# Memory cross-attention in both layers: scores and value products moved to split float32r operands, with their scratch placed in existing tiles

A Trainium2 kernel in Tile, reviewed for correctness before it was run.

## The reference

~~~python
import math
import jax, jax.numpy as jnp
from jax import lax
import numpy as np
D_MODEL = 2048
BATCH = 1
SEQ = 256
DEPTH = 2
N_A_LAYERS = DEPTH // 2
N_B_LAYERS = DEPTH - N_A_LAYERS
MEM_LEN = 256
MEM_HEADS = 4
MEM_HEAD_DIM = 128
MEM_WIDTH = MEM_HEADS * MEM_HEAD_DIM
MIX_WIDTH = D_MODEL
POOL_WIDTH = MIX_WIDTH - MEM_WIDTH
POOL_WINDOWS = (2, 4, 8, 16)
N_POOL_GROUPS = len(POOL_WINDOWS)
POOL_GROUP = POOL_WIDTH // N_POOL_GROUPS
DIFF_HEAD_DIM = 64
DIFF_V_DIM = 2 * DIFF_HEAD_DIM
DIFF_HEADS = POOL_WIDTH // DIFF_V_DIM
DIFF_QK_WIDTH = DIFF_HEADS * DIFF_HEAD_DIM
DIFF_V_WIDTH = DIFF_HEADS * DIFF_V_DIM
KV_WIDTH = 2 * DIFF_QK_WIDTH + DIFF_V_WIDTH
ROPE_THETA = 500000.0
ROPE_DIM = DIFF_HEAD_DIM // 4
D_FF = 4 * D_MODEL
Q_BLOCK = 128
EPS = 1e-6
NEG_INF = -1e30
kernel_name = 'yoco_pool_diffattn_memory_hybrid'
def rms_norm(x, g):
    xf = x.astype(jnp.float32)
    y = xf * lax.rsqrt(jnp.mean(xf * xf, axis=-1, keepdims=True) + EPS)
    return (y * g.astype(jnp.float32)).astype(x.dtype)
def rope_tables(seq):
    pos = jnp.arange(seq, dtype=jnp.float32)
    inv = ROPE_THETA ** (-(jnp.arange(ROPE_DIM // 2, dtype=jnp.float32) * 2.0) / ROPE_DIM)
    ang = pos[:, None] * inv[None, :]
    return jnp.cos(ang), jnp.sin(ang)
def partial_rope(t, cos, sin):
    half = ROPE_DIM // 2
    c = cos[None, :, None, :].astype(t.dtype)
    s = sin[None, :, None, :].astype(t.dtype)
    r1, r2, rest = t[..., :half], t[..., half:ROPE_DIM], t[..., ROPE_DIM:]
    return jnp.concatenate([r1 * c - r2 * s, r1 * s + r2 * c, rest], axis=-1)
def causal_multiscale_pool(u):
    B, S, _ = u.shape
    groups = u.astype(jnp.float32).reshape(B, S, N_POOL_GROUPS, POOL_GROUP)
    csum = jnp.cumsum(groups, axis=1)
    t = jnp.arange(S)
    outs = []
    for g, w in enumerate(POOL_WINDOWS):
        cg = csum[:, :, g]
        lag = jnp.pad(cg, ((0, 0), (w, 0), (0, 0)))[:, :S]
        count = jnp.minimum(t + 1, w).astype(jnp.float32)[None, :, None]
        outs.append((cg - lag) / count)
    mean = jnp.stack(outs, axis=2)
    return (mean - groups).astype(u.dtype)
def memory_cross_attention(q, mem, mem_norm_g, w_mem_kv, mq_g, mk_g):
    B, S, _ = q.shape
    M = mem.shape[1]
    mkv = rms_norm(mem, mem_norm_g) @ w_mem_kv
    k = mkv[..., :MEM_WIDTH].reshape(B, M, MEM_HEADS, MEM_HEAD_DIM)
    v = mkv[..., MEM_WIDTH:].reshape(B, M, MEM_HEADS, MEM_HEAD_DIM)
    q = rms_norm(q.reshape(B, S, MEM_HEADS, MEM_HEAD_DIM), mq_g)
    k = rms_norm(k, mk_g)
    s = jnp.einsum('bqhd,bkhd->bhqk', q, k).astype(jnp.float32) * (MEM_HEAD_DIM ** -0.5)
    p = jax.nn.softmax(s, axis=-1).astype(v.dtype)
    o = jnp.einsum('bhqk,bkhd->bqhd', p, v)
    return o.reshape(B, S, MEM_WIDTH)
def differential_attention(q1, q2, k1, k2, v, lam):
    B, S, H, dk = q1.shape
    dv = v.shape[-1]
    nb = S // Q_BLOCK
    scale = dk ** -0.5
    key_pos = jnp.arange(S)
    def blockify(t):
        return t.reshape(B, nb, Q_BLOCK, H, dk).transpose(1, 0, 2, 3, 4)
    def one_block(args):
        q1b, q2b, start = args
        q_pos = start + jnp.arange(Q_BLOCK)
        mask = key_pos[None, :] <= q_pos[:, None]
        def probs(qb, k):
            s = jnp.einsum('bqhd,bkhd->bhqk', qb, k).astype(jnp.float32) * scale
            return jax.nn.softmax(jnp.where(mask, s, NEG_INF), axis=-1)
        a = probs(q1b, k1) - lam * probs(q2b, k2)
        return jnp.einsum('bhqk,bkhd->bqhd', a.astype(v.dtype), v)
    starts = jnp.arange(nb) * Q_BLOCK
    out = lax.map(one_block, (blockify(q1), blockify(q2), starts))
    return out.transpose(1, 0, 2, 3, 4).reshape(B, S, H, dv)
def shared_kv(x, kv_norm, w_kv, k_norm, cos, sin):
    B, S, _ = x.shape
    kv = rms_norm(x, kv_norm) @ w_kv
    k1 = kv[..., :DIFF_QK_WIDTH].reshape(B, S, DIFF_HEADS, DIFF_HEAD_DIM)
    k2 = kv[..., DIFF_QK_WIDTH:2 * DIFF_QK_WIDTH].reshape(B, S, DIFF_HEADS, DIFF_HEAD_DIM)
    v = kv[..., 2 * DIFF_QK_WIDTH:].reshape(B, S, DIFF_HEADS, DIFF_V_DIM)
    k1 = partial_rope(rms_norm(k1, k_norm), cos, sin)
    k2 = partial_rope(rms_norm(k2, k_norm), cos, sin)
    return k1, k2, v
def squared_relu_mlp(h, w1, w2):
    z = jax.nn.relu(h @ w1)
    return (z * z) @ w2
def setup_inputs(seed: int = 0) -> dict:
    key = jax.random.key(seed)
    ks = jax.random.split(key, 20)
    f32 = jnp.float32
    def nrm(k, shape, scale):
        return jax.random.normal(k, shape, f32) * scale
    def gain(k, shape, noise=0.02):
        return 1.0 + noise * jax.random.normal(k, shape, f32)
    return {
        'x': nrm(ks[0], (BATCH, SEQ, D_MODEL), 1.0),
        'mem': nrm(ks[1], (BATCH, MEM_LEN, D_MODEL), 1.0),
        'mix_norm': gain(ks[2], (DEPTH, D_MODEL)),
        'w_in': nrm(ks[3], (DEPTH, D_MODEL, MIX_WIDTH), D_MODEL ** -0.5),
        'w_out': nrm(ks[4], (DEPTH, MIX_WIDTH, D_MODEL), 0.5 * MIX_WIDTH ** -0.5),
        'mem_norm': gain(ks[5], (DEPTH, D_MODEL)),
        'w_mem_kv': nrm(ks[6], (DEPTH, D_MODEL, 2 * MEM_WIDTH), D_MODEL ** -0.5),
        'mem_q_norm': gain(ks[7], (DEPTH, MEM_HEAD_DIM)),
        'mem_k_norm': gain(ks[8], (DEPTH, MEM_HEAD_DIM)),
        'ffn_norm': gain(ks[9], (DEPTH, D_MODEL)),
        'w_ff1': nrm(ks[10], (DEPTH, D_MODEL, D_FF), D_MODEL ** -0.5),
        'w_ff2': nrm(ks[11], (DEPTH, D_FF, D_MODEL), 0.5 * D_FF ** -0.5),
        'pool_w': nrm(ks[12], (N_A_LAYERS, N_POOL_GROUPS, POOL_GROUP, POOL_GROUP), POOL_GROUP ** -0.5),
        'pool_scale': gain(ks[13], (N_A_LAYERS, POOL_WIDTH), 0.1),
        'kv_norm': gain(ks[14], (D_MODEL,)),
        'w_kv': nrm(ks[15], (D_MODEL, KV_WIDTH), D_MODEL ** -0.5),
        'k_norm': gain(ks[16], (DIFF_HEAD_DIM,)),
        'q_norm': gain(ks[17], (N_B_LAYERS, DIFF_HEAD_DIM)),
        'diff_lambda': nrm(ks[18], (N_B_LAYERS, 4, DIFF_HEAD_DIM), 0.1),
        'subln_norm': gain(ks[19], (N_B_LAYERS, DIFF_V_DIM)),
    }
def reference(x, mem, mix_norm, w_in, w_out, mem_norm, w_mem_kv, mem_q_norm, mem_k_norm,
              ffn_norm, w_ff1, w_ff2, pool_w, pool_scale, kv_norm, w_kv, k_norm, q_norm,
              diff_lambda, subln_norm):
    B, S, _ = x.shape
    cos, sin = rope_tables(S)
    sk1 = sk2 = sv = None
    for i in range(DEPTH):
        if i == N_A_LAYERS:
            sk1, sk2, sv = shared_kv(x, kv_norm, w_kv, k_norm, cos, sin)
        u = rms_norm(x, mix_norm[i]) @ w_in[i]
        if i < N_A_LAYERS:
            a = i
            pooled = causal_multiscale_pool(u[..., :POOL_WIDTH])
            token_out = jnp.einsum('bsgc,gcd->bsgd', pooled, pool_w[a]).reshape(B, S, POOL_WIDTH) * pool_scale[a]
            mem_q = u[..., POOL_WIDTH:]
        else:
            b = i - N_A_LAYERS
            lam_init = 0.8 - 0.6 * math.exp(-0.3 * i)
            q1 = u[..., :DIFF_QK_WIDTH].reshape(B, S, DIFF_HEADS, DIFF_HEAD_DIM)
            q2 = u[..., DIFF_QK_WIDTH:2 * DIFF_QK_WIDTH].reshape(B, S, DIFF_HEADS, DIFF_HEAD_DIM)
            q1 = partial_rope(rms_norm(q1, q_norm[b]), cos, sin)
            q2 = partial_rope(rms_norm(q2, q_norm[b]), cos, sin)
            lq = diff_lambda[b].astype(jnp.float32)
            lam = jnp.exp(jnp.sum(lq[0] * lq[1])) - jnp.exp(jnp.sum(lq[2] * lq[3])) + lam_init
            o = differential_attention(q1, q2, sk1, sk2, sv, lam)
            token_out = (rms_norm(o, subln_norm[b]) * (1.0 - lam_init)).reshape(B, S, DIFF_V_WIDTH)
            mem_q = u[..., 2 * DIFF_QK_WIDTH:]
        mem_out = memory_cross_attention(mem_q, mem, mem_norm[i], w_mem_kv[i], mem_q_norm[i], mem_k_norm[i])
        x = x + jnp.concatenate([token_out, mem_out], axis=-1) @ w_out[i]
        x = x + squared_relu_mlp(rms_norm(x, ffn_norm[i]), w_ff1[i], w_ff2[i])
    return x
_drawn_inputs = setup_inputs
def setup_inputs(seed=0):
    import zlib
    import numpy as np
    out = dict(_drawn_inputs(seed))
    spreads = {}
    factors = {'mix_norm': 6.318,
     'mem_norm': 8.0,
     'mem_q_norm': 8.0,
     'mem_k_norm': 8.0,
     'ffn_norm': 3.539,
     'kv_norm': 8.0,
     'k_norm': 8.0,
     'q_norm': 8.0,
     'subln_norm': 8.0}
    for name, (base, spread) in spreads.items():
        noise = np.random.default_rng([zlib.crc32(name.encode()), seed]).standard_normal(out[name].shape)
        drawn = base * np.exp(spread * noise) if base else spread * noise
        out[name] = __import__('jax').numpy.asarray(drawn.astype(out[name].dtype))
    for name, factor in factors.items():
        out[name] = (out[name] * factor).astype(out[name].dtype)
    return out
~~~

## The kernel before

This version passed the check below.

Parts that the change does not touch are left out, as marked.

~~~python
import math
from contextlib import ExitStack
import numpy as np
import concourse.bass as bass
import concourse.tile as tile
from concourse import mybir
from concourse._compat import with_exitstack
F32 = mybir.dt.float32
F32R = mybir.dt.float32r
BF16 = mybir.dt.bfloat16
AF = mybir.ActivationFunctionType
ALU = mybir.AluOpType
AX = mybir.AxisListType
PSUM = bass.MemoryType.PSUM
P = 128
T = 256
NK = 16
HEADS = 12
EPS = 1e-6
LAM_INIT = 0.8 - 0.6 * math.exp(-0.3)
NH = 725
NBLK = 5796
SLOTS, AHEAD, LOADS, KOFF, RAWS = 6, 3, 3, 2, 4
CN = 0.5 ** (1.0 / 3.0)
LNC = math.log(CN)
G_MIX, G_MEM, G_FFN, G_KV = 0, 32, 64, 96
G_PS, G_MQ, G_MK, G_QN, G_KN, G_SUB = 112, 124, 126, 128, 129, 130
G_QR, G_KR = 131, 163
NPAR = 195
C_ID, C_MASK, C_COS, C_SIN, C_INV = 0, 128, 256, 288, 320
NCST = 336
NLAM = 256
WIN = (2, 4, 8, 16)
# ... lines 34 to 79 left out
class Feed:
    def __init__(self, tc, wst, wpool, rows, plan, dry):
# ... lines 82 to 90 left out
        if not dry:
            self.hi = wpool.tile([P, SLOTS * 512], F32R, name="hi_ring")
            self.lo = wpool.tile([P, SLOTS * 512], F32R, name="lo_ring")
            self.busy = [False] * SLOTS
            self.at = 0
    def load(self, upto):
        while self.lp < min(upto, len(self.plan.loads)):
# ... lines 98 to 100 left out
            if r[0] == "N":
                n = min(1024, (self.plan.npos - 8 * r[1]) * P)
                t = self.wpool.tile([P, 1024], F32, tag="raw", bufs=RAWS, name=f"raw{h}")
            elif r[2] and r[1] % 32 > 29:
                t = self.spare[r[1] % 2]
            else:
                t = self.rows.tile([P, 1024], F32, tag="rows", bufs=3, name=f"slab{h}")
# ... lines 108 to 113 left out
    def _slots(self, n):
# ... lines 115 to 120 left out
        return a
    def _split(self, job, src, n):
        a = self._slots(n)
        if a is None:
# ... lines 125 to 130 left out
    def _prepare(self, p):
# ... lines 132 to 147 left out
        if p[0] in "KL":
            one = add(t1, ra[:, 0:512], rb[:, 0:512])
            if self.gate:
                self.tc.add_manual_dep(
# ... lines 152 to 222 left out
def program(ctx, tc, plan, dry, xT, memT, par, lam, cst, wst, yT):
    nc = tc.nc
    cp = ctx.enter_context(tc.tile_pool(name="cp", bufs=1))
    sp = ctx.enter_context(tc.tile_pool(name="sp", bufs=1))
    wp = ctx.enter_context(tc.tile_pool(name="wp", bufs=1))
    tp = ctx.enter_context(tc.tile_pool(name="tp", bufs=1))
    pp = ctx.enter_context(tc.tile_pool(name="pp", bufs=1, space=PSUM))
# ... lines 230 to 243 left out
    def vt(name):
        return tp.tile([P, T], F32, tag="v", bufs=6, name=name)
    def mmt(name):
        return pp.tile([P, 512], F32, tag="mm", bufs=3, name=name)
    def stt(out, a, s, b, op0, op1, **kw):
        nc.vector.scalar_tensor_tensor(out=out, in0=a, scalar=s, in1=b, op0=op0, op1=op1, **kw)
    param = cp.tile([P, NPAR], F32, name="param")
    const = cp.tile([P, NCST], F32, name="const")
    memraw = sp.tile([P, NK, T], F32, tag="S1", name="memraw")
    resid = cp.tile([P, NK, T], F32, name="resid")
# ... lines 254 to 269 left out
    ones_d = cp.tile([P, P], F32, name="ones_d")
    ones_h = cp.tile([P, 2], F32, name="ones_h")
    eps = cp.tile([P, 1], F32, name="eps")
    lnc = cp.tile([P, 1], F32, name="lnc")
# ... lines 274 to 277 left out
    warm = pp.tile([P, P], F32, tag="st", bufs=1, name="warm")
    for _ in range(13):
        nc.tensor.matmul(warm, ones_d, ones_d, start=True, stop=True)
    def gcol(c):
        return param[:, c : c + 1]
    def rsqrt(out, mean):
# ... lines 284 to 292 left out
    def rsqrt_cols(out, v):
        n = v.shape[-1]
        w = [tp.tile([P, 16], F32, tag="w8", bufs=8, name="rc")[:, :n] for _ in range(4)]
# ... lines 296 to 300 left out
    def stat(name):
        return pp.tile([P, T], F32, tag="st", bufs=1, name=name)
    def split_gain(dst, src, g):
        nc.scalar.activation(dst[:, 0:T], src, AF.Copy, scale=g)
        stt(dst[:, T : 2 * T], src, g, dst[:, 0:T].bitcast(F32), ALU.mult, ALU.subtract)
    def split_plain(dst, src):
        nc.scalar.copy(dst[:, 0:T], src)
        nc.vector.tensor_sub(dst[:, T : 2 * T], src, dst[:, 0:T].bitcast(F32))
    def a_part(ps, w, l, n, ks, xs, first=True, last=True, between=None):
        ks = list(ks)
        i = 0
# ... lines 312 to 351 left out
    def rstd_from(name):
        st = stat("st_" + name)
        nc.tensor.matmul(st, ones_d, acc[name], start=True, stop=True)
        r = cp.tile([P, T], F32, tag="r_" + name, name="r_" + name)
        rsqrt(r, st)
        return r
    def columns(name):
# ... lines 359 to 364 left out
        v = tp.tile([P, 2], F32, tag="m2", bufs=12, name="cv")
        nc.vector.tensor_scalar_add(v, st[:, 0:4].rearrange("p (a b) -> p a b", b=2)[:, :, 0], EPS)
        col = cp.tile([P, 2], F32, tag="c_" + name, name="c_" + name)
        rsqrt_cols(col, v)
        col2 = cp.tile([P, 2], F32, tag="d_" + name, name="d_" + name)
        nc.vector.tensor_mul(col2, col, col)
        return col, col2
    def key_rows(ps, cols, d):
        n = 512 // d
        raw = tp.tile([P, 2, 512], F32, tag="rows", bufs=3, name="krow")
        v = tp.tile([P, 2, n], F32, tag="w16", bufs=6, name="kv")
        for t in range(2):
            nc.scalar.activation(raw[:, t, :], ps[t], AF.Copy, scale=cols[0][:, t : t + 1])
            sq = tp.tile([P, 512], F32, tag="rowsq", bufs=1, name="ksq")
# ... lines 379 to 384 left out
        y = tp.tile([P, 2 * n], F32, tag="w16", bufs=6, name="ky")
        rsqrt_cols(y, v)
        for t in range(2):
            rows = raw[:, t, :].rearrange("p (h d) -> p h d", d=d)
            yb = y[:, t * n : t * n + n].unsqueeze(2).to_broadcast([P, n, d])
            nc.vector.tensor_mul(rows, rows, yb)
        return raw
    def query_rows(ps, cols, d):
        raw = tp.tile([P, 2, 512], F32, tag="rows", bufs=3, name="qrow")
        n = 512 // d
        v = tp.tile([P, 2 * n], F32, tag="w16", bufs=6, name="qv")
        for t in range(2):
            nc.scalar.copy(raw[:, t, :], ps[t])
            sq = tp.tile([P, 512], F32, tag="rowsq", bufs=1, name="qsq")
            nc.scalar.activation(sq, raw[:, t, :], AF.Square, scale=d ** -0.5)
            nc.vector.tensor_reduce(
                out=v[:, n * t : n * t + n], in_=sq.rearrange("p (h d) -> p h d", d=d),
                axis=AX.X, op=ALU.add,
            )
            nc.vector.tensor_scalar(
                out=v[:, n * t : n * t + n], in0=v[:, n * t : n * t + n],
                scalar1=cols[1][:, t : t + 1], scalar2=EPS, op0=ALU.mult, op1=ALU.add,
            )
        return raw, v
    def query_scale(v, cols):
        n = v.shape[-1] // 2
        y = tp.tile([P, 2 * n], F32, tag="y16", bufs=3, name="qy")
        rsqrt_cols(y, v)
        for t in range(2):
            nc.vector.tensor_scalar_mul(
                y[:, n * t : n * t + n], y[:, n * t : n * t + n], cols[0][:, t : t + 1]
            )
        return y
    def rope(raw, tabs):
        for t in range(2):
            rows = raw[:, t, :].rearrange("p (h d) -> p h d", d=64)
            c, s = (x[:, 16 * t : 16 * t + 16].unsqueeze(1) for x in tabs)
            a = tp.tile([P, 8, 16], F32, tag="rope_a", bufs=2, name="ra")
            b = tp.tile([P, 8, 16], F32, tag="rope_b", bufs=2, name="rb")
# ... lines 424 to 431 left out
    def rope_tables(g, name):
        tabs = []
        for i, c in enumerate((C_COS, C_SIN)):
            t = cp.tile([P, 32], F32, name=f"{name}{i}")
            gb = param[:, g + 16 * i : g + 16 * i + 16].unsqueeze(1).to_broadcast([P, 2, 16])
            nc.vector.tensor_mul(
                t.rearrange("p (a b) -> p a b", a=2),
                const[:, c : c + 32].rearrange("p (a b) -> p a b", a=2), gb,
            )
            tabs.append(t)
        return tabs
    def turn_rows(raw, i, dst, g):
        t4 = pp.tile([P, 2, T], F32, tag="t", bufs=1, name="tr")
        for c in range(2):
            for t in range(2):
                nc.tensor.transpose(
                    t4[:, c, t * P : t * P + P], raw[:, t, (i + c) * P : (i + c) * P + P], ident
                )
        nc.scalar.activation(dst, t4, AF.Copy, scale=g)
    def mem_query(src, gq, cols):
        q = vt("mq")
        sq = vt("mq_sq")
        nc.scalar.activation(q, src, AF.Copy, scale=gq)
        nc.scalar.activation(sq, src, AF.Square)
        y = tp.tile([P, 2], F32, tag="m2", bufs=12, name="mq_y")
        def stats():
            st = stat("st_mq")
            for t in range(2):
                nc.tensor.matmul(
                    st[:, 2 * t : 2 * t + 2], sq[:, t * P : t * P + P], ones_h,
                    start=True, stop=True,
                )
            v2 = tp.tile([P, 2], F32, tag="m2", bufs=12, name="mq_v")
            nc.vector.tensor_mul(v2, st[:, 0:4].rearrange("p (a b) -> p a b", b=2)[:, :, 0], cols[1])
            nc.vector.tensor_scalar_add(v2, v2, EPS)
            rsqrt_cols(y, v2)
            nc.vector.tensor_mul(y, y, cols[0])
        at(2, stats)
        return q, y
    def mem_head(q, y, k, v, e, pT, out, lag, pv_lag=6):
        def scores():
            s = pp.tile([P, 2, T], F32, tag="s", bufs=2, name="ms")
            for t in range(2):
                nc.tensor.matmul(s[:, t, :], q[:, t * P : t * P + P], k, start=True, stop=True)
            m = tp.tile([P, 2], F32, tag="m2", bufs=12, name="mm_max")
            nc.vector.tensor_reduce(out=m, in_=s, axis=AX.X, op=ALU.max, negate=True)
            nc.vector.tensor_mul(m, m, y)
            z = tp.tile([P, 2], F32, tag="m2", bufs=12, name="mm_sum")
            for t in range(2):
                nc.scalar.activation(
                    e[:, t, :], s[:, t, :], AF.Exp, bias=m[:, t : t + 1], scale=y[:, t : t + 1],
                    accum_out=z[:, t : t + 1],
                )
            zr = tp.tile([P, 2], F32, tag="m2", bufs=12, name="mm_rec")
            nc.vector.reciprocal(zr, z)
            for t in range(2):
                nc.vector.tensor_scalar_mul(e[:, t, :], e[:, t, :], zr[:, t : t + 1])
        def turn():
            t4 = pp.tile([P, 2, T], F32, tag="t", bufs=1, name="mt")
            for mb in range(2):
                for t in range(2):
                    nc.tensor.transpose(
                        t4[:, mb, t * P : t * P + P], e[:, t, mb * P : mb * P + P], ident
                    )
            nc.scalar.copy(pT, t4)
        def pv():
            o = pp.tile([P, T], F32, tag="o", bufs=1, name="mo")
            for mb in range(2):
                nc.tensor.matmul(o, v(mb), pT[:, mb, :], start=mb == 0, stop=mb == 1)
            nc.scalar.copy(out[:, 0:T], o)
            nc.vector.tensor_sub(out[:, T : 2 * T], o, out[:, 0:T].bitcast(F32))
        at(lag, scores)
        at(lag + 4, turn)
        at(lag + pv_lag, pv)
    def mem_gain(l):
        g = cp.tile([P, 1], F32, tag=f"mqg{l}", name=f"mqg{l}")
        nc.vector.tensor_scalar_mul(g, gcol(G_MQ + l), 128.0 ** -0.5)
        return g
    def add_square(key, src, first, act=False):
        if first:
            acc[key] = tp.tile([P, T], F32, tag="acc", bufs=1, name="acc")
            nc.gpsimd.tensor_mul(acc[key], src, src)
            return
        sq = vt("psq")
        if act:
            nc.scalar.activation(sq, src, AF.Square)
        else:
            nc.gpsimd.tensor_mul(sq, src, src)
        nc.gpsimd.tensor_add(acc[key], acc[key], sq)
    def later_square(n):
        if n == 0:
            acc["x"] = tp.tile([P, T], F32, tag="acc", bufs=1, name="acc")
            nc.scalar.activation(acc["x"], resid[:, 0, :], AF.Square)
            return
        sq = vt("later")
        nc.scalar.activation(sq, resid[:, n, :], AF.Square)
        nc.vector.tensor_add(acc["x"], acc["x"], sq)
    def resid_add(ps, n):
        nc.vector.tensor_add(resid[:, n, :], resid[:, n, :], ps[:, 0:T])
        return nc.vector.tensor_add(resid[:, n, :], resid[:, n, :], ps[:, T : 2 * T])
    def resid_done(n, splits, square=True):
        for dst, g in splits:
            split_gain(dst[:, n, :], resid[:, n, :], gcol(g + n))
        if square:
            add_square("x", resid[:, n, :], n == 0)
    def ffn(l, xs, tags, done):
        z = sp.tile([P, NK, 512], F32R, tag=tags[0], name=f"z{l}")
        sit = sp.tile([P, 8, 1024], F32R, tag=tags[1], name=f"sit{l}")
        room = sp.tile([P, 6144], F32, tag="big", name=f"room{l}")
# ... lines 541 to 548 left out
        def evict(ps):
            x = outs[cnt[0] % 3]
            cnt[0] += 1
            nc.scalar.copy(x, ps)
            return x
        def high(j):
            nc.scalar.copy(z[:, j, 0:T], stage[j % 8])
        def low(j):
            nc.vector.tensor_sub(z[:, j, T : 2 * T], stage[j % 8], z[:, j, 0:T].bitcast(F32))
        def combine(i):
# ... lines 559 to 577 left out
        def up_tile(q, i, ps):
# ... lines 579 to 581 left out
            y = evict(ps)
            def first():
                nc.vector.tensor_add(y[:, 0:T], y[:, 0:T], y[:, T : 2 * T])
                stt(y[:, 0:T], y[:, 0:T], 0.0, r[0], ALU.max, ALU.mult)
            at(1, first)
            at(3, lambda: nc.scalar.activation(stage[i % 8], y[:, 0:T], AF.Square))
            if q == 0 or i > 0:
                convert(i, 3)
        def down_tile(q, n, ps, between=None):
            end = l == 1 and q == 3 and n == 7
            if end:
# ... lines 593 to 604 left out
        def bank():
            return pp.tile([P, 512], F32, tag="st", bufs=1, name="x_bank")
        def product(p, q, i, a, hi, lo):
            ps = banks[p]
            first, last = q == 0 and i == 0, q == 3 and i == 7
# ... lines 610 to 637 left out
        def open_banks():
            tags = (("mm", 3), ("mm", 3), ("mm", 3), ("s", 2), ("s", 2), ("o", 1), ("t", 1))
            for p, (tag, bufs) in enumerate(tags):
                banks.append(pp.tile([P, 512], F32, tag=tag, bufs=bufs, name=f"p{p}"))
        def finish_banks():
            p1, p2, p5, p6, p3, p7, p4 = banks
            low = tp.tile([P, 2, 512], F32, tag="rows", bufs=3, name="c_a")
            upp = tp.tile([P, 2, 512], F32, tag="rows", bufs=3, name="c_b")
# ... lines 646 to 657 left out
            def turn(h):
                c = 8 + 2 * h
                t4 = pp.tile([P, 2, T], F32, tag="t", bufs=1, name="ct")
# ... lines 661 to 668 left out
            for h in range(4):
                at(8 + h, lambda h=h: turn(h))
        groups = ((0,), (1, 2), (3,))
        for i in range(4):
# ... lines 673 to 695 left out
        )
        def last(q=3):
            jobs = [(i, j) for i in range(4, 8) for j in range(4)]
            now_at = []
# ... lines 700 to 706 left out
            def between(n):
                return lambda b: some(ends[n][b // 4]) if b > 0 and b % 4 == 0 else None
            for n in range(8):
                if n < 6:
# ... lines 711 to 713 left out
                ps = bank() if n < 6 else mmt("ff2")
                down_tile(q, n, ps, between(n) if n < 6 else None)
        return last
    big = sp.tile([P, 6144], F32, tag="big", name="big0")
    ups = [big[:, i * 816 : i * 816 + 816].rearrange("p (c t) -> p c t", c=3) for i in range(2)]
    sbs = [
        big[:, 1632 + i * 816 : 1632 + i * 816 + 816].rearrange("p (c t) -> p c t", c=3)
        for i in range(2)
    ]
    mk = big[:, 3264:4288].rearrange("p (h t) -> p h t", h=4)
    ebuf = [
        big[:, 4288 + i * 512 : 4800 + i * 512].rearrange("p (a t) -> p a t", a=2) for i in range(2)
    ]
    pTb = big[:, 5312:5824].rearrange("p (a t) -> p a t", a=2)
    for u in ups:
        nc.vector.memset(u[:, :, 0:16], 0.0)
    mems = sp.tile([P, NK, 512], F32R, tag="S0", name="mems0")
    xs = sp.tile([P, NK, 512], F32R, tag="S2", name="xs0")
    def mem_chunk(k):
        split_gain(mems[:, k, :], memraw[:, k, :], gcol(G_MEM + k))
    def x_chunk(k):
        split_gain(xs[:, k, :], resid[:, k, :], gcol(G_MIX + k))
    def two_squares(key, src, k):
        two = src[:, k : k + 2, :].rearrange("p a t -> p (a t)")
        if k == 0:
            acc[key] = tp.tile([P, 2 * T], F32, tag="acc2", bufs=1, name="acc2")
            nc.scalar.activation(acc[key], two, AF.Square)
            return
        sq = tp.tile([P, 512], F32, tag="rowsq", bufs=1, name="sq2")
        nc.scalar.activation(sq, two, AF.Square)
        nc.vector.tensor_add(acc[key], acc[key], sq)
        if k == NK - 2:
            both, acc[key] = acc[key], tp.tile([P, T], F32, tag="acc", bufs=1, name="acc")
            nc.vector.tensor_add(acc[key], both[:, 0:T], both[:, T : 2 * T])
    mem_chunk(0)
    kps = [mmt("mk0") for _ in range(2)]
    vps = [pp.tile([P, 512], F32, tag="s", bufs=2, name="mv0") for _ in range(2)]
    mem_c = []
    for k in range(NK):
        if k + 1 < NK:
# ... lines 754 to 761 left out
            two_squares("mem", memraw, k - 2)
        if k >= 6:
            x_chunk(k - 6)
        wide_step(kps, ("w_mem_kv", 0, k, 0, 4), mems, k)
        wide_step(vps, ("w_mem_kv", 0, k, 1, 4), mems, k)
    two_squares("mem", memraw, NK - 2)
    mem_c.extend(columns("mem"))
    mrow = key_rows(kps, mem_c, P)
    for i in range(2):
        at(7 + i, lambda i=i: turn_rows(mrow, 2 * i, mk[:, 2 * i : 2 * i + 2, :], gcol(G_MK)))
    mv = tp.tile([P, 2, 512], F32, tag="rows", bufs=3, name="mv0")
    for t in range(2):
        nc.scalar.activation(mv[:, t, :], vps[t], AF.Copy, scale=mem_c[0][:, t : t + 1])
    cat = sp.tile([P, NK, 512], F32R, tag="S0", name="cat0")
    lamt = vt("lamt")
    nc.sync.dma_start(lamt, lam)
    lp = lamt.rearrange("p (a d) -> p a d", a=4)
    ld = tp.tile([P, 2], F32, tag="m2", bufs=12, name="ld")
    for i in range(2):
        lt = vt("lt")
        nc.vector.tensor_mul(lt[:, 0:64], lp[:, 2 * i, :], lp[:, 2 * i + 1, :])
        nc.vector.tensor_reduce(out=ld[:, i : i + 1], in_=lt[:, 0:64], axis=AX.X, op=ALU.add)
    le = tp.tile([P, 2], F32, tag="m2", bufs=12, name="le")
    nc.scalar.activation(le, ld, AF.Exp)
    nlam = cp.tile([P, 1], F32, name="nlam")
    nc.vector.tensor_sub(nlam, le[:, 1:2], le[:, 0:1])
    nc.vector.tensor_scalar_add(nlam, nlam, -LAM_INIT)
    mqg0 = mem_gain(0)
    x_r, x_c = [], []
    ps = [mmt("mq0"), pp.tile([P, 512], F32, tag="o", bufs=1, name="mq0")]
    for k in range(NK):
# ... lines 793 to 796 left out
        if k == 12:
            x_r.append(rstd_from("x"))
            x_c.extend(columns("x"))
        wide_step(ps, ("w_in", 0, k, 3, 4), xs, k)
    rows0, v0 = query_rows(ps, x_c, P)
    y0 = query_scale(v0, x_c)
    mq0 = tp.tile([P, 4, T], F32, tag="rows", bufs=3, name="mq0")
    for i in range(2):
        at(4 + i, lambda i=i: turn_rows(rows0, 2 * i, mq0[:, 2 * i : 2 * i + 2, :], mqg0))
    for h in range(4):
        mem_head(
            mq0[:, h, :], y0.rearrange("p (t h) -> p t h", t=2)[:, :, h], mk[:, h, :],
            lambda mb, h=h: mv[:, mb, h * P : h * P + P], ebuf[h % 2], pTb, cat[:, 12 + h, :],
            6 + 4 * h, 8,
        )
    pooled = sp.tile([P, 12, 512], F32R, tag="S1", name="pooled")
    def group_u(g):
        up = ups[g % 2]
        for c in range(3):
            ps = mmt("u")
            a_part(ps, "w_in", 0, 3 * g + c, range(NK), xs)
            low = vt("u_c")
            nc.scalar.copy(low, ps[:, T : 2 * T])
            nc.vector.tensor_add(low, ps[:, 0:T], low)
            nc.vector.tensor_mul(up[:, c, 16:], low, x_r[0])
        w = WIN[g]
        steps = []
        cur = up
        for i in range(g + 1):
            d = 1 << i
            lo = 2 * d - 1
            nxt = sbs[i % 2]
            steps.append((nxt[:, :, lo:], cur[:, :, lo:], cur[:, :, lo - d : 272 - d]))
            cur = nxt
        for i, (o, a, b) in enumerate(steps):
            at(i + 1, lambda o=o, a=a, b=b: nc.vector.tensor_add(o, a, b))
        res = sbs[(g + 1) % 2][:, :, 16:]
        def mean():
            stt(res, cur[:, :, 16:], 1.0 / w, up[:, :, 16:], ALU.mult, ALU.subtract)
            inv = const[:, C_INV : C_INV + w].unsqueeze(1).to_broadcast([P, 3, w])
            nc.vector.tensor_mul(res[:, :, 0:w], cur[:, :, 16 : 16 + w], inv)
            nc.vector.tensor_sub(res[:, :, 0:w], res[:, :, 0:w], up[:, :, 16 : 16 + w])
        at(g + 2, mean)
        for c in range(3):
            at(g + 3 + c, lambda c=c: split_plain(pooled[:, 3 * g + c, :], res[:, c, :]))
    def group_w(g):
        for n in range(3):
            tag, bufs = ("s", 2) if n < 2 else ("o", 1)
            ps = pp.tile([P, 512], F32, tag=tag, bufs=bufs, name="pw")
            for i in range(3):
                hi, lo = feed.block(("pool_w", g, i, n, 1))
                x_i = pooled[:, 3 * g + i, :]
                nc.tensor.matmul(ps[:, 0:T], hi, x_i[:, 0:T], start=i == 0, stop=False)
                nc.tensor.matmul(ps[:, 0:T], hi, x_i[:, T : 2 * T], start=False, stop=False)
                nc.tensor.matmul(ps[:, 0:T], lo, x_i[:, 0:T], start=False, stop=i == 2)
                feed.used()
                if feed.pos % 4 == 0:
                    tick()
            split_gain(cat[:, 3 * g + n, :], ps[:, 0:T], gcol(G_PS + 3 * g + n))
    def out_tiles(l, cat, lead, ks, fx, between, later):
        def tile_bank(n):
            if n in (3, 4):
                return pp.tile([P, 512], F32, tag="s", bufs=2, name="wo")
            return mmt("wo")
        def close(ps, n):
            done = resid_add(ps, n)
            if n == 2 and not dry:
                feed.gate = done.ins.name
            resid_done(n, [(fx, G_FFN + 16 * l)])
        first = []
        for tiles, parts in lead:
            for part in parts:
# ... lines 869 to 897 left out
    fx = sp.tile([P, NK, 512], F32R, tag="S2", name="fx0")
    lead0 = [9, 10, 11, 6, 7, 8, 3, 4, 5, 12, 13, 14, 15]
    out_tiles(0, cat, [(range(3), [lead0])], [0, 1, 2], fx, last_group, ())
    x_in = []
    down = ffn(0, fx, ("S1", "S0"), lambda n: resid_done(n, [(x_in[0], G_KV)], False))
    x_kv = sp.tile([P, NK, 512], F32R, tag="S2", name="x_kv")
    x_in.append(x_kv)
    down()
    for n in range(NK):
        at(2 + n // 2, lambda n=n: later_square(n))
    x_mx = sp.tile([P, NK, 512], F32R, tag="S0", name="x_mx")
    for n in range(NK):
        at(14 + 2 * n, lambda n=n: split_gain(x_mx[:, n, :], resid[:, n, :], gcol(G_MIX + 16 + n)))
    kv = sp.tile([P, 6144], F32, tag="big", name="big1")
    kT = kv[:, 0:3072].rearrange("p (c t) -> p c t", c=12)
    vv = kv[:, 3072:6144].rearrange("p (a d) -> p a d", a=2)
    mems1 = sp.tile([P, NK, 512], F32R, tag="S1", name="mems1")
    def mem_again(p):
        t = wp.tile([P, 4, T], F32, tag="raw", bufs=4, name="memraw1")
        nc.sync.dma_start(t, memT[:, 4 * p : 4 * p + 4, :])
        for k in range(4):
            at(
                6 + 2 * k,
                lambda k=k: split_gain(mems1[:, 4 * p + k, :], t[:, k, :], gcol(G_MEM + 16 + 4 * p + k)),
            )
    for p in range(4):
        at(46 + 9 * p, lambda p=p: mem_again(p))
    ktab = rope_tables(G_KR, "krope")
    qtab = rope_tables(G_QR, "qrope")
    qcol = cp.tile([P, 1], F32, name="qcol")
    nc.vector.tensor_scalar_mul(qcol, gcol(G_QN), 0.125)
    def pair_of_banks(c, name):
        if c % 2:
            return [pp.tile([P, 512], F32, tag="s", bufs=2, name=name) for _ in range(2)]
        return [mmt(name) for _ in range(2)]
    c1 = []
    at(12, lambda: c1.extend(columns("x")))
    for c in range(3):
        ps = pair_of_banks(c, "k1")
# ... lines 937 to 939 left out
        for i in range(2):
            at(
                8 + i,
                lambda i=i, c=c, rows=rows: turn_rows(
                    rows, 2 * i, kT[:, 4 * c + 2 * i : 4 * c + 2 * i + 2, :], gcol(G_KN)
                ),
            )
    for c in range(3):
        ps = pair_of_banks(c + 1, "v1")
        b_tile(ps, "w_kv", 0, 3 + c, x_kv)
        for t in range(2):
            nc.scalar.activation(
                vv[:, t, 512 * c : 512 * c + 512], ps[t], AF.Copy, scale=c1[0][:, t : t + 1]
            )
    att = sp.tile([P, 8192], F32, tag="S2", name="att")
    mk1 = att[:, 0:1024].rearrange("p (h t) -> p h t", h=4)
    mqg1 = mem_gain(1)
    ps = pair_of_banks(0, "mk1")
    b_tile(ps, "w_mem_kv", 1, 0, mems1)
    mrow1 = key_rows(ps, mem_c, P)
    for i in range(2):
        at(7 + i, lambda i=i: turn_rows(mrow1, 2 * i, mk1[:, 2 * i : 2 * i + 2, :], gcol(G_MK + 1)))
    ps = pair_of_banks(1, "mv1")
    b_tile(ps, "w_mem_kv", 1, 1, mems1)
    mv1 = tp.tile([P, 2, 512], F32, tag="rows", bufs=3, name="mv1")
    for t in range(2):
        nc.scalar.activation(mv1[:, t, :], ps[t], AF.Copy, scale=mem_c[0][:, t : t + 1])
    off = [1024]
    def carve(n):
        off[0] += n
        return att[:, off[0] - n : off[0]]
    e1b = [carve(512).rearrange("p (m t) -> p m t", m=2) for _ in range(2)]
    e0b = [carve(256).rearrange("p (m t) -> p m t", m=2) for _ in range(2)]
    ab = [carve(384) for _ in range(2)]
    aTb = [carve(384) for _ in range(2)]
    pT1 = carve(512).rearrange("p (a t) -> p a t", a=2)
    qb = [[carve(512).rearrange("p (m t) -> p m t", m=2) for _ in range(2)] for _ in range(3)]
    em1 = carve(512).rearrange("p (a t) -> p a t", a=2)
    for pair in qb:
        nc.vector.memset(pair[0][64:128], 0.0)
        nc.vector.memset(pair[1][0:64], 0.0)
    def turn_queries(rows, i, pair):
        t4 = pp.tile([P, 2, T], F32, tag="t", bufs=1, name="tq")
        for c in range(2):
            for t in range(2):
                nc.tensor.transpose(
                    t4[:, c, t * P : t * P + P], rows[:, t, (i + c) * P : (i + c) * P + P], ident
                )
        for g, r in enumerate((slice(0, 64), slice(64, 128))):
            nc.scalar.activation(pair[g][r], t4[r], AF.Copy, scale=qcol[r])
    gsub = cp.tile([P, 1], F32, name="gsub")
    nc.vector.tensor_scalar_mul(gsub, gcol(G_SUB), 1.0 - LAM_INIT)
    idb = cp.tile([P, P], BF16, name="idb")
    nc.vector.tensor_copy(idb, ident)
    mkb = cp.tile([P, P], BF16, name="mkb")
    nc.vector.tensor_copy(mkb, const[:, C_MASK : C_MASK + P])
    cat1 = sp.tile([P, NK, 512], F32R, tag="S1", name="cat1")
    def diff_head(h, q, y, lag, pv_lag, back_lag, by_pe):
        j = h // 2
        e1, e0, a, aT = e1b[h % 2], e0b[h % 2], ab[h % 2], aTb[h % 2]
        yh = y.rearrange("p (t j m h) -> p t j m h", t=2, j=2, m=2)[:, :, j % 2, :, h % 2]
        ez = tp.tile([P, 2], F32, tag="ez", bufs=6, name="ez")
        def scores():
            s1 = pp.tile([P, 2, T], F32, tag="s", bufs=2, name="s1")
            s0 = pp.tile([P, 2, P], F32, tag="s", bufs=2, name="s0")
            if by_pe:
                for m in range(2):
                    kk = kT[:, 6 * m + j, :]
                    nc.tensor.matmul(s1[:, m, :], q[:, m, P:T], kk, start=True, stop=False)
                    nc.tensor.matmul(s1[:, m, P:T], idb, mkb, start=False, stop=True)
                for m in range(2):
                    kk = kT[:, 6 * m + j, 0:P]
                    nc.tensor.matmul(s0[:, m, :], q[:, m, 0:P], kk, start=True, stop=False)
                    nc.tensor.matmul(s0[:, m, :], idb, mkb, start=False, stop=True)
            else:
                for m in range(2):
                    kk = kT[:, 6 * m + j, :]
                    nc.tensor.matmul(s1[:, m, :], q[:, m, P:T], kk, start=True, stop=True)
                for m in range(2):
                    kk = kT[:, 6 * m + j, 0:P]
                    nc.tensor.matmul(s0[:, m, :], q[:, m, 0:P], kk, start=True, stop=True)
                mask = const[:, C_MASK : C_MASK + P].unsqueeze(1).to_broadcast([P, 2, P])
                nc.vector.tensor_add(s1[:, :, P:T], s1[:, :, P:T], mask)
                nc.vector.tensor_add(s0, s0, mask)
            mx = tp.tile([P, 2, 2], F32, tag="m4", bufs=6, name="mx")
            z = tp.tile([P, 2, 2], F32, tag="m4", bufs=6, name="z")
            for t, s in ((1, s1), (0, s0)):
                nc.vector.tensor_reduce(out=mx[:, t, :], in_=s, axis=AX.X, op=ALU.max, negate=True)
            nc.vector.tensor_mul(mx, mx, yh)
            for t, s, e in ((1, s1, e1), (0, s0, e0)):
                for m in range(2):
                    nc.scalar.activation(
                        e[:, m, :], s[:, m, :], AF.Exp, bias=mx[:, t, m : m + 1],
                        scale=yh[:, t, m : m + 1], accum_out=z[:, t, m : m + 1],
                    )
            zr = tp.tile([P, 2], F32, tag="m2", bufs=12, name="zr")
            nc.vector.reciprocal(zr, z[:, :, 1])
            stt(zr, zr, nlam, z[:, :, 0], ALU.mult, ALU.mult)
            stt(ez, z[:, :, 0], EPS, z[:, :, 0], ALU.mult, ALU.mult)
            for t, e, dst in ((1, e1, a[:, P : P + T]), (0, e0, a[:, 0:P])):
                stt(dst, e[:, 1, :], zr[:, t : t + 1], e[:, 0, :], ALU.mult, ALU.add)
        def turn():
            t3 = pp.tile([P, 384], F32, tag="t", bufs=1, name="dt")
            for i in range(3):
                nc.tensor.transpose(t3[:, i * P : i * P + P], a[:, i * P : i * P + P], ident)
            nc.scalar.copy(aT, t3)
        def pv():
            o = pp.tile([P, 2, P], F32, tag="o", bufs=1, name="do")
            hs = slice(h * P, h * P + P)
            nc.tensor.matmul(o[:, 0, :], aT[:, 0:P], vv[:, 0, hs], start=True, stop=True)
            nc.tensor.matmul(o[:, 1, :], aT[:, P:T], vv[:, 0, hs], start=True, stop=False)
            nc.tensor.matmul(o[:, 1, :], aT[:, T : T + P], vv[:, 1, hs], start=False, stop=True)
            osb = vt("osb").rearrange("p (a b) -> p a b", a=2)
            if by_pe:
                nc.vector.tensor_copy(osb, o)
                o = osb
            ss = tp.tile([P, 2], F32, tag="m2", bufs=12, name="o_ss")
# ... lines 1057 to 1061 left out
            v = tp.tile([P, 2], F32, tag="m2", bufs=12, name="o_v")
            stt(v, ss, 1.0 / P, ez, ALU.mult, ALU.add)
            yo = tp.tile([P, 2], F32, tag="m2", bufs=12, name="o_y")
            rsqrt_cols(yo, v)
            for t in range(2):
                nc.vector.tensor_scalar_mul(osb[:, t, :], o[:, t, :], yo[:, t : t + 1])
            def back():
                f = pp.tile([P, T], F32, tag="st", bufs=1, name="o_t")
                for t in range(2):
                    nc.tensor.transpose(f[:, t * P : t * P + P], osb[:, t, :], ident)
                split_gain(cat1[:, h, :], f, gsub)
            at(back_lag, back)
        at(lag, scores)
        at(lag + 4, turn)
        at(lag + pv_lag, pv)
    for c in range(3):
# ... lines 1078 to 1082 left out
        for i in range(2):
            j = 2 * c + i
            q = qb[j % 3]
            at(4 + i, lambda i=i, q=q, rows=rows: turn_queries(rows, 2 * i, q))
            for g in range(2):
                h = 2 * i + g
                diff_head(
                    2 * j + g, q[g], y, 6 + 4 * h, *((8, 4 if c == 0 else 3) if c < 2 else (7, 3)), False
                )
    for h in range(4):
        ps = mmt("mq1")
        c_tile(ps, "w_in", 1, 12 + h, range(NK), x_mx)
        q, y = mem_query(ps[:, 0:T], mqg1, c1)
        mem_head(
            q, y, mk1[:, h, :], lambda mb, h=h: mv1[:, mb, h * P : h * P + P],
            em1, pT1, cat1[:, 12 + h, :], 4, 7,
        )
    fx1 = sp.tile([P, NK, 512], F32R, tag="S0", name="fx1")
    parts = [list(range(8)), [12, 8, 13]]
    lead1 = [(range(3), parts), (range(3, 5), [parts[0] + parts[1]])]
    out_tiles(1, cat1, lead1, [9, 14, 10, 15, 11], fx1, flush, (0, 1, 3, 7, 10))
    down = ffn(1, fx1, ("S2", "S1"), lambda n: nc.sync.dma_start(yT[:, n, :], resid[:, n, :]))
    down()
    flush()
    assert feed.pos + 16 * feed.slab_no == NBLK, feed.pos
def _constants():
    c = np.zeros((P, NCST), np.float32)
    c[:, C_ID : C_ID + P] = np.eye(P)
    c[:, C_MASK : C_MASK + P] = np.where(np.arange(P)[None, :] > np.arange(P)[:, None], -1e30, 0.0)
    pos = np.arange(T, dtype=np.float32)
    inv = np.float32(500000.0) ** (-(np.arange(8, dtype=np.float32) * np.float32(2.0)) / np.float32(16.0))
    ang = (pos[:, None] * inv[None, :].astype(np.float32)).astype(np.float32)
    cos, sin = np.cos(ang), np.sin(ang)
    for t in range(2):
        r = slice(t * P, t * P + P)
        c[:, C_COS + 16 * t : C_COS + 16 * t + 16] = np.concatenate([cos[r], cos[r]], 1)
        c[:, C_SIN + 16 * t : C_SIN + 16 * t + 16] = np.concatenate([-sin[r], sin[r]], 1)
    c[:, C_INV : C_INV + 16] = (1.0 / np.arange(1, 17)).astype(np.float32)
    return c
def _params(a):
    p = np.zeros((P, NPAR), np.float32)
    for l in range(2):
# ... lines 1125 to 1127 left out
        p[:, G_MQ + l] = a["mem_q_norm"][l]
        p[:, G_MK + l] = a["mem_k_norm"][l]
    p[:, G_KV : G_KV + 16] = a["kv_norm"].reshape(16, P).T
    p[:, G_PS : G_PS + 12] = a["pool_scale"][0].reshape(12, P).T
    for c, rows, g in ((G_QN, G_QR, a["q_norm"][0]), (G_KN, G_KR, a["k_norm"])):
        for b in (0, 64):
            p[b : b + 16, c] = 1.0
            p[b + 16 : b + 64, c] = g[16:]
        p[:, rows : rows + 32] = np.concatenate([g[0:16], g[8:16], g[0:8]])[None]
    p[:, G_SUB] = a["subln_norm"][0]
    return p
def kernel(**inputs):
# ... lines 1140 to 1152 left out
    args = [
        nc.dram_tensor(n, v.shape, mybir.dt.from_np(v.dtype), kind="ExternalInput").ap()
        for n, v in arrays.items()
    ]
    args.append(nc.dram_tensor("in_w", (NH, P, 1024), F32, kind="ExternalInput").ap())
    args.append(nc.dram_tensor("out_y", (P, NK, T), F32, kind="ExternalOutput").ap())
# ... lines 1159 to 1178 left out
~~~

## The change

The memory attention's score and value products move from plain float32 matmuls to three float32r products of high and low halves (hi·hi, hi·lo, lo·hi), the form the projections already use. Keys, values, queries and transposed probabilities each gain a rounded high part and a residual low part, made by one ScalarE copy and one VectorE subtract. The extra halves live in space that is idle at the time: unused chunks of `cat`, `pooled` and `cat1`, and the `acc`, `acc2`, `rowsq` and `rows` slots. The softmax normalisation moves from VectorE to ScalarE to balance the load.

~~~diff
--- before.py
+++ after.py
@@ -439,20 +439,28 @@
                 const[:, c : c + 32].rearrange("p (a b) -> p a b", a=2), gb,
             )
             tabs.append(t)
         return tabs
-    def turn_rows(raw, i, dst, g):
+    def turn_rows(raw, i, dst, g, low=None):
         t4 = pp.tile([P, 2, T], F32, tag="t", bufs=1, name="tr")
         for c in range(2):
             for t in range(2):
                 nc.tensor.transpose(
                     t4[:, c, t * P : t * P + P], raw[:, t, (i + c) * P : (i + c) * P + P], ident
                 )
         nc.scalar.activation(dst, t4, AF.Copy, scale=g)
+        if low is not None:
+            stt(low, t4, g, dst.bitcast(F32), ALU.mult, ALU.subtract)
+    def split_rows(hi, lo, ps, cols):
+        nc.scalar.activation(hi, ps, AF.Copy, scale=cols)
+        stt(lo, ps, cols, hi.bitcast(F32), ALU.mult, ALU.subtract)
     def mem_query(src, gq, cols):
         q = vt("mq")
         sq = vt("mq_sq")
+        ql = tp.tile([P, T], F32R, tag="acc", bufs=1, name="mq_lo")
+        q = q.bitcast(F32R)
         nc.scalar.activation(q, src, AF.Copy, scale=gq)
+        stt(ql, src, gq, q.bitcast(F32), ALU.mult, ALU.subtract)
         nc.scalar.activation(sq, src, AF.Square)
         y = tp.tile([P, 2], F32, tag="m2", bufs=12, name="mq_y")
         def stats():
             st = stat("st_mq")
@@ -466,14 +474,18 @@
             nc.vector.tensor_scalar_add(v2, v2, EPS)
             rsqrt_cols(y, v2)
             nc.vector.tensor_mul(y, y, cols[0])
         at(2, stats)
-        return q, y
+        return (q, ql), y
     def mem_head(q, y, k, v, e, pT, out, lag, pv_lag=6):
+        def product(out, a, b, first, last):
+            nc.tensor.matmul(out, a[0], b[0], start=first, stop=False)
+            nc.tensor.matmul(out, a[0], b[1], start=False, stop=False)
+            nc.tensor.matmul(out, a[1], b[0], start=False, stop=last)
         def scores():
             s = pp.tile([P, 2, T], F32, tag="s", bufs=2, name="ms")
             for t in range(2):
-                nc.tensor.matmul(s[:, t, :], q[:, t * P : t * P + P], k, start=True, stop=True)
+                product(s[:, t, :], [x[:, t * P : t * P + P] for x in q], k, True, True)
             m = tp.tile([P, 2], F32, tag="m2", bufs=12, name="mm_max")
             nc.vector.tensor_reduce(out=m, in_=s, axis=AX.X, op=ALU.max, negate=True)
             nc.vector.tensor_mul(m, m, y)
             z = tp.tile([P, 2], F32, tag="m2", bufs=12, name="mm_sum")
@@ -484,21 +496,22 @@
                 )
             zr = tp.tile([P, 2], F32, tag="m2", bufs=12, name="mm_rec")
             nc.vector.reciprocal(zr, z)
             for t in range(2):
-                nc.vector.tensor_scalar_mul(e[:, t, :], e[:, t, :], zr[:, t : t + 1])
+                nc.scalar.activation(e[:, t, :], e[:, t, :], AF.Copy, scale=zr[:, t : t + 1])
         def turn():
             t4 = pp.tile([P, 2, T], F32, tag="t", bufs=1, name="mt")
             for mb in range(2):
                 for t in range(2):
                     nc.tensor.transpose(
                         t4[:, mb, t * P : t * P + P], e[:, t, mb * P : mb * P + P], ident
                     )
-            nc.scalar.copy(pT, t4)
+            nc.scalar.copy(pT[0], t4)
+            nc.vector.tensor_sub(pT[1], t4, pT[0].bitcast(F32))
         def pv():
             o = pp.tile([P, T], F32, tag="o", bufs=1, name="mo")
             for mb in range(2):
-                nc.tensor.matmul(o, v(mb), pT[:, mb, :], start=mb == 0, stop=mb == 1)
+                product(o, v(mb), [x[:, mb, :] for x in pT], mb == 0, mb == 1)
             nc.scalar.copy(out[:, 0:T], o)
             nc.vector.tensor_sub(out[:, T : 2 * T], o, out[:, 0:T].bitcast(F32))
         at(lag, scores)
         at(lag + 4, turn)
@@ -719,13 +732,11 @@
     sbs = [
         big[:, 1632 + i * 816 : 1632 + i * 816 + 816].rearrange("p (c t) -> p c t", c=3)
         for i in range(2)
     ]
-    mk = big[:, 3264:4288].rearrange("p (h t) -> p h t", h=4)
     ebuf = [
         big[:, 4288 + i * 512 : 4800 + i * 512].rearrange("p (a t) -> p a t", a=2) for i in range(2)
     ]
-    pTb = big[:, 5312:5824].rearrange("p (a t) -> p a t", a=2)
     for u in ups:
         nc.vector.memset(u[:, :, 0:16], 0.0)
     mems = sp.tile([P, NK, 512], F32R, tag="S0", name="mems0")
     xs = sp.tile([P, NK, 512], F32R, tag="S2", name="xs0")
@@ -764,16 +775,23 @@
             x_chunk(k - 6)
         wide_step(kps, ("w_mem_kv", 0, k, 0, 4), mems, k)
         wide_step(vps, ("w_mem_kv", 0, k, 1, 4), mems, k)
     two_squares("mem", memraw, NK - 2)
+    pooled = sp.tile([P, NK, 512], F32R, tag="S1", name="pooled")
+    mv_lo = pooled[:, 14:16, :]
     mem_c.extend(columns("mem"))
     mrow = key_rows(kps, mem_c, P)
+    cat = sp.tile([P, NK, 512], F32R, tag="S0", name="cat0")
+    mk, mk_lo, mq_lo = (
+        cat[:, 2 * i : 2 * i + 2, :].rearrange("p c (a t) -> p (c a) t", a=2) for i in range(3)
+    )
+    pTb, pT_lo = (cat[:, 6 + i, :].rearrange("p (a t) -> p a t", a=2) for i in range(2))
     for i in range(2):
-        at(7 + i, lambda i=i: turn_rows(mrow, 2 * i, mk[:, 2 * i : 2 * i + 2, :], gcol(G_MK)))
-    mv = tp.tile([P, 2, 512], F32, tag="rows", bufs=3, name="mv0")
+        c = slice(2 * i, 2 * i + 2)
+        at(7 + i, lambda i=i, c=c: turn_rows(mrow, 2 * i, mk[:, c, :], gcol(G_MK), mk_lo[:, c, :]))
+    mv = tp.tile([P, 2, 512], F32R, tag="rows", bufs=3, name="mv0")
     for t in range(2):
-        nc.scalar.activation(mv[:, t, :], vps[t], AF.Copy, scale=mem_c[0][:, t : t + 1])
-    cat = sp.tile([P, NK, 512], F32R, tag="S0", name="cat0")
+        split_rows(mv[:, t, :], mv_lo[:, t, :], vps[t], mem_c[0][:, t : t + 1])
     lamt = vt("lamt")
     nc.sync.dma_start(lamt, lam)
     lp = lamt.rearrange("p (a d) -> p a d", a=4)
     ld = tp.tile([P, 2], F32, tag="m2", bufs=12, name="ld")
@@ -799,18 +817,19 @@
             x_c.extend(columns("x"))
         wide_step(ps, ("w_in", 0, k, 3, 4), xs, k)
     rows0, v0 = query_rows(ps, x_c, P)
     y0 = query_scale(v0, x_c)
-    mq0 = tp.tile([P, 4, T], F32, tag="rows", bufs=3, name="mq0")
+    mq0 = tp.tile([P, 4, T], F32R, tag="rows", bufs=3, name="mq0")
     for i in range(2):
-        at(4 + i, lambda i=i: turn_rows(rows0, 2 * i, mq0[:, 2 * i : 2 * i + 2, :], mqg0))
+        c = slice(2 * i, 2 * i + 2)
+        at(4 + i, lambda i=i, c=c: turn_rows(rows0, 2 * i, mq0[:, c, :], mqg0, mq_lo[:, c, :]))
     for h in range(4):
         mem_head(
-            mq0[:, h, :], y0.rearrange("p (t h) -> p t h", t=2)[:, :, h], mk[:, h, :],
-            lambda mb, h=h: mv[:, mb, h * P : h * P + P], ebuf[h % 2], pTb, cat[:, 12 + h, :],
-            6 + 4 * h, 8,
+            (mq0[:, h, :], mq_lo[:, h, :]), y0.rearrange("p (t h) -> p t h", t=2)[:, :, h],
+            (mk[:, h, :], mk_lo[:, h, :]),
+            lambda mb, h=h: [x[:, mb, h * P : h * P + P] for x in (mv, mv_lo)],
+            ebuf[h % 2], (pTb, pT_lo), cat[:, 12 + h, :], 6 + 4 * h, 8,
         )
-    pooled = sp.tile([P, 12, 512], F32R, tag="S1", name="pooled")
     def group_u(g):
         up = ups[g % 2]
         for c in range(3):
             ps = mmt("u")
@@ -951,29 +970,37 @@
             nc.scalar.activation(
                 vv[:, t, 512 * c : 512 * c + 512], ps[t], AF.Copy, scale=c1[0][:, t : t + 1]
             )
     att = sp.tile([P, 8192], F32, tag="S2", name="att")
-    mk1 = att[:, 0:1024].rearrange("p (h t) -> p h t", h=4)
     mqg1 = mem_gain(1)
     ps = pair_of_banks(0, "mk1")
     b_tile(ps, "w_mem_kv", 1, 0, mems1)
     mrow1 = key_rows(ps, mem_c, P)
-    for i in range(2):
-        at(7 + i, lambda i=i: turn_rows(mrow1, 2 * i, mk1[:, 2 * i : 2 * i + 2, :], gcol(G_MK + 1)))
     ps = pair_of_banks(1, "mv1")
     b_tile(ps, "w_mem_kv", 1, 1, mems1)
-    mv1 = tp.tile([P, 2, 512], F32, tag="rows", bufs=3, name="mv1")
+    cat1 = sp.tile([P, NK, 512], F32R, tag="S1", name="cat1")
+    mk1_lo = cat1[:, 12:16, 0:T]
+    mv1_lo = cat1[:, 12:16, T : 2 * T].rearrange("p h (a d) -> p h a d", a=2)
+    mv1 = tp.tile([P, 2, 512], F32R, tag="rows", bufs=3, name="mv1")
+    mk1 = tp.tile([P, 4, T], F32R, tag="rows", bufs=3, name="mk1")
     for t in range(2):
-        nc.scalar.activation(mv1[:, t, :], ps[t], AF.Copy, scale=mem_c[0][:, t : t + 1])
+        four = "p (h d) -> p h d"
+        hi, v4 = mv1[:, t, :].rearrange(four, h=4), ps[t].rearrange(four, h=4)
+        split_rows(hi, mv1_lo[:, :, t, :], v4, mem_c[0][:, t : t + 1])
+    for i in range(2):
+        c = slice(2 * i, 2 * i + 2)
+        at(
+            1 + i,
+            lambda i=i, c=c: turn_rows(mrow1, 2 * i, mk1[:, c, :], gcol(G_MK + 1), mk1_lo[:, c, :]),
+        )
     off = [1024]
     def carve(n):
         off[0] += n
         return att[:, off[0] - n : off[0]]
     e1b = [carve(512).rearrange("p (m t) -> p m t", m=2) for _ in range(2)]
     e0b = [carve(256).rearrange("p (m t) -> p m t", m=2) for _ in range(2)]
     ab = [carve(384) for _ in range(2)]
     aTb = [carve(384) for _ in range(2)]
-    pT1 = carve(512).rearrange("p (a t) -> p a t", a=2)
     qb = [[carve(512).rearrange("p (m t) -> p m t", m=2) for _ in range(2)] for _ in range(3)]
     em1 = carve(512).rearrange("p (a t) -> p a t", a=2)
     for pair in qb:
         nc.vector.memset(pair[0][64:128], 0.0)
@@ -992,9 +1019,8 @@
     idb = cp.tile([P, P], BF16, name="idb")
     nc.vector.tensor_copy(idb, ident)
     mkb = cp.tile([P, P], BF16, name="mkb")
     nc.vector.tensor_copy(mkb, const[:, C_MASK : C_MASK + P])
-    cat1 = sp.tile([P, NK, 512], F32R, tag="S1", name="cat1")
     def diff_head(h, q, y, lag, pv_lag, back_lag, by_pe):
         j = h // 2
         e1, e0, a, aT = e1b[h % 2], e0b[h % 2], ab[h % 2], aTb[h % 2]
         yh = y.rearrange("p (t j m h) -> p t j m h", t=2, j=2, m=2)[:, :, j % 2, :, h % 2]
@@ -1088,15 +1114,18 @@
                 h = 2 * i + g
                 diff_head(
                     2 * j + g, q[g], y, 6 + 4 * h, *((8, 4 if c == 0 else 3) if c < 2 else (7, 3)), False
                 )
+    pT1 = tp.tile([P, 2, T], F32R, tag="acc2", bufs=1, name="pT1")
+    pT1_lo = tp.tile([P, 2, T], F32R, tag="rowsq", bufs=1, name="pT1_lo")
     for h in range(4):
         ps = mmt("mq1")
         c_tile(ps, "w_in", 1, 12 + h, range(NK), x_mx)
         q, y = mem_query(ps[:, 0:T], mqg1, c1)
         mem_head(
-            q, y, mk1[:, h, :], lambda mb, h=h: mv1[:, mb, h * P : h * P + P],
-            em1, pT1, cat1[:, 12 + h, :], 4, 7,
+            q, y, (mk1[:, h, :], mk1_lo[:, h, :]),
+            lambda mb, h=h: (mv1[:, mb, h * P : h * P + P], mv1_lo[:, h, mb, :]),
+            em1, (pT1, pT1_lo), cat1[:, 12 + h, :], 4, 7,
         )
     fx1 = sp.tile([P, NK, 512], F32R, tag="S0", name="fx1")
     parts = [list(range(8)), [12, 8, 13]]
     lead1 = [(range(3), parts), (range(3, 5), [parts[0] + parts[1]])]
~~~

## The check

The check is the build for the chip, then a run in the instruction-level simulator with its race detector on. The run must end, and the outputs must be finite and agree with the reference within bounds. The ways it can end:

A. it passes
B. a data race: two accesses to the same memory (SBUF, PSUM or DRAM) that nothing orders, a PSUM bank conflict among them
C. a semaphore race: a wait that different increments can meet, or an increment or clear that is not ordered with a wait and can change what the wait sees
D. deadlock or hang: instructions wait on each other for ever, whether the build finds the cycle, the simulator stops, or the run times out
E. NaN or inf turns up in an output or on the way
F. wrong values: finite, but they differ from the reference by more than the check allows
G. a read of memory that was never written or still holds another tile's data, or an access out of bounds
H. the build refuses the kernel: no space, an operand or instruction that the hardware rules do not allow, or a check of the builder such as low-precision accumulation
I. the chip stops the program with an error

## The review, before the run

**Layer 0 scratch inside `cat`.** This is the first risk, because `cat` is also the output.
- `mk`, `mk_lo` and `mq_lo` take chunks 0–5, and `pTb`, `pT_lo` take 6 and 7. `group_w(g)` later writes `cat[:, 3 * g + n, :]`, so program order decides.
- Heads are registered at `6 + 4 * h`. Head 3 reads its scores operands at tick 18 and `pT` at tick 26.
- `lead0 = [9, 10, 11, 6, 7, 8, 3, 4, 5, ...]` with `[0, 1, 2]` left for last says the groups run 3, 2, 1, 0.
- A `group_u` has 48 blocks. At the four blocks per tick seen in `group_w`, that is 12 ticks.
- `group_w(2)`, the first writer of 6 and 7, needs group 2's `split_plain` at lag 7 after tick 24, so it comes no earlier than tick 31. Chunks 0–5 are overwritten later still. Safe.
- `cat` succeeds `mems` in S0, whose last readers are the wide steps already emitted. `mk` is written at ticks 7 and 8 of a 16-step loop, before any score.

**`pooled` in S1.** Its first write is now `mv_lo`, after the last `memraw` read in `two_squares("mem", memraw, NK - 2)`. Chunks 14 and 15 never meet chunks 0–11. Sixteen chunks is the size `mems1` already gives the tag, so no space is added.

**Layer 1 scratch in `cat1[:, 12:16]`.** Head h reads only `mk1_lo[:, h]` and `mv1_lo[:, h]`, which lie in chunk 12+h. Its own `pv` overwrites that chunk only after the matmuls into `o` that read it. `cat1` is now first written after the last `mems1` matmul. Safe.

**`rows`, three slots.**
- `mrow1`, `mv1` and `mk1` fill the tag. The first `qrow` takes `mrow1`'s slot, freed by the transposes at ticks 1 and 2.
- Each later `qrow` follows the previous one's `turn_queries` at ticks 4 and 5, within a 16-step tile. Tight, but not circular.
- FFN slabs come well after head 3's `pv`.

**`acc`, one slot.** `ql` of head h is last read in `scores` at lag 4. `c_tile` for the next head should contain four ticks, so that read is emitted before the next `mem_query`. The earlier `acc["x"]` ends with `columns("x")`. The next one starts when output tile 0 closes, which needs every head.

**`acc2` and `rowsq`.** `pT1` and `pT1_lo` hold their slots from tick 12 to tick 27. The visible `rowsq` users (`key_rows`, `query_rows`, `two_squares`) are finished by then. The elided square in `diff_head.pv` still runs at ticks 13–25. If it took `rowsq`, it would wait on `pT1_lo` while holding the single `o` bank, a deadlock. A [P, T] temporary more naturally comes from `vt`. This place deserves the least trust.

**PSUM.**
- In `product`, only the first matmul starts and only the last stops. For `pv`, `mb == 0, mb == 1` give one group of six.
- In `scores`, t=1's start clears written bits over the whole bank, as the Trainium skill's PSUM page says, but t=0 is complete by then if same-bank order holds.
- In `mem_query`, the VectorE `stt(ql, src, ...)` and the ScalarE `activation(sq, src, AF.Square)` read one bank with no data dependence. That would collide unless the framework orders same-bank accesses, which it is stated to do for any pair within a tensor.
- In the other splits the VectorE read depends on the ScalarE result.

**Shapes and dtypes.** `"p c (a t) -> p (c a) t"` merges strides 512 and 256 cleanly. `mv1_lo[:, :, t, :]` and `v4` are both [P, 4, 128]. All six operands are float32r, written as float32r by ScalarE or VectorE. Each VectorE op has at most one PSUM tensor input.

**Buffers unchanged in timing.** `em1`, `ebuf` and the single `pT` keep their lags.

**Numerics.** Only lo·lo is dropped. Logits of order 64 (gains of 8 on q and k) leave an error comparable with the existing split projections.

A 73%, B 5%, C 1%, D 7%, E 1%, F 5%, G 3%, H 5%, I 0%.
Forecast: A

## The result

The version passed the check. It also gave the right result on a Trainium2 chip.

## Why

The change adds no new engine pattern beyond the split products the projections already use. The risk is placement: the new halves live in tiles that other code overwrites. It holds because the readers of each half are emitted before the overwriting write, and the framework orders accesses to one tile by emission.

**Chunks 0–7 of `cat`.** They hold `mk`, `mk_lo`, `mq_lo`, `pTb` and `pT_lo` until `group_w` writes `cat[:, 3 * g + n, :]`. Head 3 has lag 6 + 4·3 = 18, so its scores read keys at tick 18 and its `pv` reads `pT` at tick 26. `lead0 = [9, 10, 11, 6, 7, 8, 3, 4, 5, ...]` points to groups running 3, 2, 1, 0, and group 3 touches no scratch. Two `group_u` calls of 48 blocks, at four blocks a tick, take 24 ticks. Group 2's last `split_plain` is at lag 7, tick 31, so chunks 6 and 7 are free by then. With group 0 first, its inputs would be ready near tick 17, before head 3's scores at tick 18 (not run). The loop over groups and the body of `a_part` are left out, so the order and the tick rate (four blocks a tick, as `group_w` shows) are inferred.

**The single `pTb`, `pT_lo`.** Head h's `pv` is at 14 + 4h, and head h+1's `turn` falls on that same tick. The order rests on head h being registered first and on `at`, whose body is left out, keeping that order within a tick. The version before had the same lags with one `pTb` and passed.

**Chunks 12–15 of `cat1`.** `mk1_lo = cat1[:, 12:16, 0:T]` and `mv1_lo`, in the other half, are laid out by head. Head h's `pv` writes `cat1[:, 12 + h, :]` after its own matmuls have read it, and later heads use later chunks. Had keys filled chunks 12–13 and values 14–15, head 1's output, at lag 11, would have overwritten head 3's low keys in chunk 13 one tick before head 3's scores, which come eight ticks of registration plus lag 4 later (not run).

**First write of `cat1`.** The tag S1 belongs to `mems1` until the last `mv1` matmul. The split of the values comes after `b_tile(ps, "w_mem_kv", 1, 1, mems1)`, and `turn_rows` for `mk1` moved from lag 7 before that tile to lag 1 after it. At the old place, the write of `mk1_lo` could have been emitted among matmuls that still read `mems1`. That write would then have to wait for a release that depends on those matmuls (not run).

**Slots.**
- `rows` has three: `mrow1`, `mv1`, `mk1`. `mrow1`'s last reads are the transposes at ticks 1 and 2, which leaves one slot for each `qrow` in turn. Each `qrow` is finished at tick 5 after it, for the first two within a 16-step tile.
- `ql` takes the one `acc` slot. Its reader is at lag 4, and 16 blocks of the next `c_tile` give four ticks.
- `pooled` grows to `NK` chunks, the size `mems1` and `cat1` already need in S1.

**Accumulation.** `product(o, v(mb), ..., mb == 0, mb == 1)` starts once and stops once over six matmuls. Passing `True, True` there, as `scores` does, would restart at `mb == 1` and lose the first half of the keys (not run). In `scores`, the t=0 group is complete before t=1 starts in the same bank.

**Numerics.** Only lo·lo is dropped, and both the check and the chip accepted the result. The actual margin is not shown.

**Not settled.** The lines between `ss` and `v` in `diff_head.pv`, the bodies of `c_tile` and `b_tile`, and the slab prefetch are left out. The pass shows that no cycle over slots arises there, but not which tag each temporary uses.

## On a chip

In `mem_query` VectorE and ScalarE both read one PSUM bank; the Trainium skill's page on PSUM says two engines on one bank and quadrant at once raise an error, reads included, so the framework's same-bank ordering must hold there. The check counts a PSUM bank conflict as a data race, and it found none. A simulator pass leaves open whether the chip rounds float32r operands as the simulator does, on which nothing is shown beyond the fact that this version gave the right result on a Trainium2 chip.

## The review in hindsight

The forecast was right. The deciding steps were the tick counts for the borrowed chunks, above all that `group_w(2)` "comes no earlier than tick 31" against head 3's `pv` at 26, and the per-head layout: "Its own `pv` overwrites that chunk only after the matmuls into `o` that read it."

The deadlock it feared, a square in `diff_head.pv` waiting on `pT1_lo` while holding the `o` bank, lay in left-out lines and did not occur. It was stated as conditional, which the listing allowed.

One step was right but brief: "keep their lags" rests the single `pT` on the version before, which passed with the same lags. In layer 0, head h's `pv` and head h+1's `turn` share a tick, so safety rests on registration order. The review did not count that out, although `6 + 4 * h, 8` and `at(lag + 4, turn)` show it.

## What to carry to other kernels

When scratch moves into a tile that will later hold results, count the last read of each piece against the first result write into that piece, in emission order. Where steps overwrite scratch one after another, laying it out along the same index as the result helps; check that each step overwrites only what has been read for the last time. When a borrowed tile shares a slot with an older one, check whether its first write comes after the older tile's last reader; if it does not, check that this reader does not depend on that write, and move deferred callbacks if it does. When one matmul becomes several, check that start and stop still open and close exactly one accumulation group.
